# A change to a kernel

A Trainium2 kernel in Tile. Each change is traced through the code before it is run; then its result is given, and at the end why.

## The inputs

From the reference program:

~~~python
D_MODEL = 1024
BATCH = 1
SEQ = 1024
DEPTH = 1
FOX_HEADS = 8
FOX_HEAD_DIM = 128
FOX_WIDTH = FOX_HEADS * FOX_HEAD_DIM
FOX_BLOCK = 128
GDN_HEADS = 8
GDN_HEAD_K = 128
GDN_HEAD_V = 128
GDN_K_WIDTH = GDN_HEADS * GDN_HEAD_K
GDN_V_WIDTH = GDN_HEADS * GDN_HEAD_V
GDN_CONV = 4
GDN_CONV_CH = 2 * GDN_K_WIDTH + GDN_V_WIDTH
GDN_CHUNK = 64
D_FF = 2816
FFN_CONV = 3
EPS = 1e-6
IN_SIZES = (FOX_WIDTH, FOX_WIDTH, FOX_WIDTH, FOX_HEADS,
            GDN_K_WIDTH, GDN_K_WIDTH, GDN_V_WIDTH, GDN_HEADS, GDN_HEADS, GDN_V_WIDTH,
            D_MODEL, D_MODEL)
D_IN = sum(IN_SIZES)
kernel_name = "fox_gdn_parallel_hybrid_convffn"
_drawn_inputs = setup_inputs
def setup_inputs(seed: int = 0) -> dict:
    key = jax.random.key(seed)
    ks = jax.random.split(key, 20)
    L, D = DEPTH, D_MODEL
    nrm = jax.random.normal
    x = nrm(ks[0], (BATCH, SEQ, D), jnp.float32)
    norm_mix = 1.0 + 0.05 * nrm(ks[1], (L, D), jnp.float32)
    w_in = nrm(ks[2], (L, D, D_IN), jnp.float32) * D ** -0.5
    fox_f_bias = 3.0 + 0.5 * nrm(ks[3], (L, FOX_HEADS), jnp.float32)
    gdn_conv_w = nrm(ks[4], (L, GDN_CONV, GDN_CONV_CH), jnp.float32) * GDN_CONV ** -0.5
    gdn_a_log = jnp.log(jax.random.uniform(ks[5], (L, GDN_HEADS), jnp.float32, 1.0, 16.0))
    dt = jnp.exp(jax.random.uniform(ks[6], (L, GDN_HEADS), jnp.float32, math.log(1e-3), math.log(1e-1)))
    gdn_dt_bias = dt + jnp.log(-jnp.expm1(-dt))
    gdn_norm = 1.0 + 0.05 * nrm(ks[7], (L, GDN_HEAD_V), jnp.float32)
    w_branch_fox = nrm(ks[8], (L, FOX_WIDTH, D), jnp.float32) * FOX_WIDTH ** -0.5
    w_branch_gdn = nrm(ks[9], (L, GDN_V_WIDTH, D), jnp.float32) * GDN_V_WIDTH ** -0.5
    w_out = nrm(ks[10], (L, D, D), jnp.float32) * D ** -0.5
    norm_ffn = 1.0 + 0.05 * nrm(ks[11], (L, D), jnp.float32)
    w_up = nrm(ks[12], (L, D, 2 * D_FF), jnp.float32) * D ** -0.5
    ffn_conv_w = nrm(ks[13], (L, FFN_CONV, 2 * D_FF), jnp.float32) * FFN_CONV ** -0.5
    w_down = nrm(ks[14], (L, D_FF, D), jnp.float32) * D_FF ** -0.5
    norm_final = 1.0 + 0.05 * nrm(ks[15], (D,), jnp.float32)
    return {"x": x, "norm_mix": norm_mix, "w_in": w_in, "fox_f_bias": fox_f_bias,
            "gdn_conv_w": gdn_conv_w, "gdn_a_log": gdn_a_log, "gdn_dt_bias": gdn_dt_bias,
            "gdn_norm": gdn_norm, "w_branch_fox": w_branch_fox, "w_branch_gdn": w_branch_gdn,
            "w_out": w_out, "norm_ffn": norm_ffn, "w_up": w_up, "ffn_conv_w": ffn_conv_w,
            "w_down": w_down, "norm_final": norm_final}
def setup_inputs(seed=0):
    import zlib
    import numpy as np
    out = dict(_drawn_inputs(seed))
    spreads = {}
    factors = {'gdn_norm': 3.276}
    for name, (base, spread) in spreads.items():
        noise = np.random.default_rng([zlib.crc32(name.encode()), seed]).standard_normal(out[name].shape)
        drawn = base * np.exp(spread * noise) if base else spread * noise
        out[name] = __import__('jax').numpy.asarray(drawn.astype(out[name].dtype))
    for name, factor in factors.items():
        out[name] = (out[name] * factor).astype(out[name].dtype)
    return out
~~~

## The kernel

This version passes the check below. Parts that the changes do not touch are left out, as marked.

~~~python
from contextlib import ExitStack
import numpy as np
import concourse.bass as bass
import concourse.tile as tile
from concourse import mybir
from concourse.masks import make_identity
F32 = mybir.dt.float32
F32R = mybir.dt.float32r
AF = mybir.ActivationFunctionType
ALU = mybir.AluOpType
AX = mybir.AxisListType
PSUM = bass.MemoryType.PSUM
DRAM = bass.MemoryType.DRAM
P = 128
S = 1024
D = 1024
KD = D // P
NT = S // P
H = 8
NB = S // P
# ... lines 21 to 25 left out
VGW = 262
QSCALE = 128.0 ** -0.5
def take(gen, n):
    for _ in range(n):
        if next(gen, DONE) is DONE:
            return False
    return True
def run(gen):
    while True:
        try:
            next(gen)
        except StopIteration as e:
            return e.value
def finish(gen):
    for _ in gen:
        pass
DONE = object()
class Block:
    def __init__(self, tc, a, out, dbg=None):
        self.tc, self.nc, self.a, self.out, self.dbg = tc, tc.nc, a, out, dbg or {}
# ... lines 46 to 48 left out
    def split(self, hi, lo, src, lo_eng=None):
        nc = self.nc
        nc.scalar.copy(hi, src)
        (lo_eng or nc.vector).tensor_tensor(lo, src, hi.bitcast(F32), ALU.subtract)
    def operand(self, src, lo_eng=None):
        oh = self.wt.tile([P, 512], F32R, tag="oh", bufs=4, name="oh")
        ol = self.wt.tile([P, 512], F32R, tag="ol", bufs=4, name="ol")
        self.split(oh, ol, src, lo_eng or self.nc.gpsimd)
        return oh, ol
    def wload(self, src):
        wr = self.st.tile([P, 1024], F32, tag="wr", bufs=3, name="wr")
        self.nc.sync.dma_start(wr, src)
        return wr
# ... lines 62 to 70 stand in the diff
            for lhs, act, first, last in ((w_h, ah, True, False), (w_h, al, False, False), (w_l, ah, False, True)):
                for j in range(2):
                    sl = slice(j * 512, (j + 1) * 512)
                    nc.tensor.matmul(ps[:, sl], lhs, act[:, k, sl],
                                     start=(first and k == 0), stop=(last and k == KD - 1))
                    yield
        return ps
    def block_product(self, ps, w, b, first):
        (w_h, w_l), (b_h, b_l) = w, b
        for k in range(4):
            sl = slice(k * P, (k + 1) * P)
            for i, (lhs, rhs) in enumerate(((w_h, b_h), (w_h, b_l), (w_l, b_h))):
                self.nc.tensor.matmul(ps, lhs[:, sl], rhs[:, k, :], start=(first and k == 0 and i == 0),
# ... lines 84 to 87 left out
    def strassen_lead(self, jobs, blk):
        banks = [self.bank() for _ in range(2 * len(jobs))]
        lead = list(zip(banks, banks[len(jobs):]))
        for job, (b, a) in zip(jobs, lead):
            w1 = self.wload(job[0])
            yield from self.block_product(a, self.operand(w1[:, 0:512]), blk["11"], True)
            yield from self.block_product(b, self.operand(w1[:, 512:1024]), blk["21"], True)
        return lead
    def strassen(self, jobs, blk, lead=(), pace=1):
# ... lines 97 to 103 left out
        def operands(i, job):
            w1, w2 = self.wload(job[0]), self.wload(job[1])
            a11, a12, a21, a22 = w1[:, 0:512], w1[:, 512:1024], w2[:, 0:512], w2[:, 512:1024]
            if i >= len(lead):
                yield self.operand(a11)
                yield self.operand(a12)
            s1 = comb(a21, a22, ALU.add)
            s2 = comb(s1, a11, ALU.subtract)
            s3 = comb(a11, a21, ALU.subtract)
            s4 = comb(a12, s2, ALU.subtract)
            for t in (s3, s1, s2, a22, s4):
                yield self.operand(t)
        def lookahead(n):
            queue = []
            for i, job in enumerate(jobs):
                for o in operands(i, job):
                    queue.append(o)
                    if len(queue) > n:
                        yield queue.pop(0)
            yield from queue
        def temp(tag):
            return sx.tile([P, 512], F32, tag=tag, bufs=1, name=tag)
        left, right = slice(0, 512), slice(512, 1024)
        ops = lookahead(2)
        rest = []
        def advance():
            n = pace
            while n and rest:
# ... lines 132 to 135 left out
        for i, (_, _, done) in enumerate(jobs):
            c1 = sx.tile([P, S], F32, tag="c", bufs=self.nc_, name="c1")
            if i < len(lead):
                b, a = lead[i]
            else:
                b, a = bank(), bank()
                yield from product(a, next(ops), blk["11"], True)
# ... lines 143 to 145 left out
            if i >= len(lead):
                yield from product(b, next(ops), blk["21"], True)
            v.tensor_tensor(c1[:, left], b, p1, ALU.add)
            advance()
            d = bank()
            yield from product(d, next(ops), blk["t3"], True)
# ... lines 152 to 155 left out
            yield from product(c, next(ops), blk["t1"], True)
            advance()
            yield from product(a, next(ops), blk["t2"], False)
# ... lines 159 to 161 left out
            v.tensor_tensor(u5, c, u, ALU.add)
            c2 = sx.tile([P, S], F32, tag="c", bufs=self.nc_, name="c2")
            v.tensor_tensor(c2[:, right], p7, u5, ALU.add)
            advance()
            yield from product(d, next(ops), blk["t4"], False)
            v.tensor_tensor(c2[:, left], d, u, ALU.add)
            rest.append(done(1, c2))
            advance()
            e = bank()
            yield from product(e, next(ops), blk["22"], True)
            v.tensor_tensor(c1[:, right], e, u5, ALU.add)
            rest.append(done(0, c1))
            advance()
        for r in rest:
            finish(r)
    def blocks(self, pool, names):
        return {n: tuple(pool.tile([P, 4, 512], F32R, name=f"b{n}{x}") for x in "hl") for n in names}
    def block_sums(self, blk, x12, x22, sl, pool):
# ... lines 180 to 182 left out
        def put(n, t):
            self.split(blk[n][0][:, :, sl], blk[n][1][:, :, sl], t, g)
# ... lines 185 to 198 left out
        v.tensor_tensor(t4, t4, part("21", 1), ALU.add)
# ... lines 200 to 202 left out
    def rsqrt(self, out, x, mul, add):
        nc = self.nc
        nc.gpsimd.tensor_scalar(out, x, float(mul), float(add), op0=ALU.mult, op1=ALU.add)
# ... lines 206 to 209 left out
        elif n > 1:
            nh = nh.to_broadcast([out.shape[0], n])
        nc.gpsimd.tensor_tensor(out, out, nh, ALU.pow)
    def run(self):
        tc = self.tc
        def pool(stack, name, **kw):
            return stack.enter_context(tc.tile_pool(name=name, bufs=1, reuse_waits="tile", **kw))
        with ExitStack() as ctx:
            self.cp = ctx.enter_context(tc.tile_pool(name="const", bufs=1))
            self.dr = ctx.enter_context(tc.tile_pool(name="scratch", bufs=1, space=DRAM))
            self.constants()
            ctx.enter_context(tc.manual_schedule(engines={mybir.EngineType.PE}))
            psum, left, right = ExitStack(), ExitStack(), ExitStack()
            def banks(small, mm=0):
                psum.close()
# ... lines 225 to 227 left out
                    self.mm = pool(psum, "ps_mm", space=PSUM)
            banks(8)
            blk = self.blocks(pool(right, "hn", side="right"), ("11", "21", "22"))
            blk = self.head_in(blk, right)
            banks(3, 5)
            self.st = pool(right, "stream", side="right")
            self.wt = pool(right, "weights", side="right")
            self.sx = pool(right, "sums", side="right")
            self.nc_ = 2
            self.project(blk, lambda: pool(left, "fox_in"))
            right.close()
            banks(3)
# ... lines 240 to 256 stand in the diff
            self.sx = pool(left, "sums2")
            self.nc_ = 3
            self.ffn_up(pool(left, "up"), jobs, blk, lead)
            left.close()
            right.close()
            psum.close()
            self.mm = pool(psum, "ps_mm3", space=PSUM)
            self.ffn_down()
            psum.close()
    def constants(self):
        nc, a, cp = self.nc, self.a, self.cp
# ... lines 268 to 278 left out
    def parameters(self):
        nc, a, cp = self.nc, self.a, self.cp
        def load(name, shape, src):
            t = cp.tile(shape, F32, name=name)
            nc.sync.dma_start(t, src)
            return t
        self.nm = load("nm", [P, KD], a["norm_mix"])
        yield
        self.nf = load("nf", [P, KD], a["norm_ffn"])
        self.cw = load("cw", [P, 24, 4], a["gdn_conv_w"])
        self.fw = load("fw", [P, 2 * KF, 3], a["ffn_conv_w"])
        self.fb = load("fb", [P, H], a["fox_f_bias"].partition_broadcast(P))
        self.al = load("al", [P, H], a["gdn_a_log"].partition_broadcast(P))
        self.db = load("db", [P, H], a["gdn_dt_bias"].partition_broadcast(P))
# ... lines 293 to 303 left out
    def head_in(self, blk, right):
        tc, nc, a = self.tc, self.nc, self.a
        self.vd = self.dr.tile([S, D], F32, name="vd")
        self.sm = self.cp.tile([P, NT, 24], F32, name="sm")
        with tc.tile_pool(name="hin", bufs=1) as pool, ExitStack() as px:
            xp = px.enter_context(tc.tile_pool(name="xin", bufs=1))
            blk = dict(blk, **self.blocks(pool, ("12",)))
            def part(k, t):
                hi, lo = blk[f"{k // 4 + 1}{t // 4 + 1}"]
                sl = slice(t % 4 * P, (t % 4 + 1) * P)
                return hi[:, k % 4, sl], lo[:, k % 4, sl]
            def wgroup(g, eng):
                wh = pool.tile([P, KD * VGW], F32R, tag="vwh", bufs=2, name="vwh")
                wl = pool.tile([P, KD * VGW], F32R, tag="vwl", bufs=2, name="vwl")
                for q in range(4):
                    sl = slice(q * 2 * VGW, (q + 1) * 2 * VGW)
                    wr = pool.tile([P, 2 * VGW], F32, tag="vwr", bufs=4, name="vwr")
                    nc.sync.dma_start(wr, a["w_tok"][g][:, sl])
                    self.split(wh[:, sl], wl[:, sl], wr, eng)
                return wh, wl
            def rows(g, t, wh, wl):
                ps = self.small()
                o = ps[:, 0:VGW]
                for k in range(KD):
# ... lines 328 to 331 left out
                    nc.tensor.matmul(o, lo, w_h, start=False, stop=(k == KD - 1))
# ... lines 333 to 340 left out
            def columns(xn, t):
                tsl = slice(t % 4 * P, (t % 4 + 1) * P)
                for g in range(2):
# ... lines 344 to 351 left out
                    self.split(hi[:, :, tsl], lo[:, :, tsl], tmp)
            def whole(n, sl):
                t = pool.tile([P, 4, P], F32, tag="tw", bufs=2, name="tw")
                hi, lo = blk[n]
                nc.gpsimd.tensor_tensor(t, hi[:, :, sl].bitcast(F32), lo[:, :, sl].bitcast(F32), ALU.add)
                return t
            for t in range(NT):
                xt = xp.tile([P, D], F32, tag="x", bufs=3, name="xt")
                nc.sync.dma_start(xt, a["x"][t * P:(t + 1) * P, :])
                if t == 0:
                    params = self.parameters()
                    take(params, 1)
# ... lines 364 to 366 left out
                elif t == 2:
                    finish(params)
# ... lines 369 to 372 left out
            px.close()
            blk.update(self.blocks(right.enter_context(tc.tile_pool(name="hnt", bufs=1, side="right", reuse_waits="tile")),
                                   ("t1", "t2", "t3", "t4")))
            scalars = self.scalars()
            for g in range(1, NVG):
                w = wgroup(g, nc.gpsimd)
                take(scalars, 1)
                for t in range(NT):
                    rows(g, t, *w)
                    if t % 4 == 2 and g < 3:
                        sl = slice((2 * (g - 1) + t // 4) * P, (2 * (g - 1) + t // 4 + 1) * P)
                        self.block_sums(blk, whole("12", sl), whole("22", sl), sl, pool)
        return {k: v for k, v in blk.items() if k != "12"}
    def scalars(self):
        tc, nc = self.tc, self.nc
        cp = self.cp
        def tl(name, h=H):
# ... lines 390 to 393 left out
        def bc(x, h=H):
            return x.unsqueeze(2).to_broadcast([P, h, NT])
        v = nc.vector
        self.gc, self.egc, self.ngc = tl("gc"), tl("egc"), tl("ngc")
        self.dkl, self.egl, self.beta = tl("dkl"), tl("egl"), tl("beta")
        self.rows_d = self.dr.tile([2 * H * NT, P], F32, name="rows")
        with tc.tile_pool(name="scal", bufs=1) as pool:
            def tw(name):
                return pool.tile([P, 2 * H, NT], F32, name=name)
            z, az, e, u, l, d = (tw(n) for n in ("z", "az", "e", "u", "l", "d"))
            v.tensor_tensor(z[:, 0:H], col(1), bc(self.db), ALU.add)
            v.scalar_tensor_tensor(z[:, H:], col(0), -1.0, bc(self.fb), op0=ALU.mult, op1=ALU.subtract)
            v.scalar_tensor_tensor(az, z, -1.0, z, op0=ALU.mult, op1=ALU.max)
            nc.scalar.activation(e, az, AF.Exp, scale=-1.0)
            v.tensor_scalar(u, e, 1.0, None, op0=ALU.add)
            nc.scalar.activation(l, u, AF.Ln)
            v.tensor_scalar(d, u, -1.0, None, op0=ALU.add)
# ... lines 411 to 413 left out
            v.tensor_tensor(l, l, d, ALU.add)
            v.scalar_tensor_tensor(l, z, 0.0, l, op0=ALU.max, op1=ALU.add)
            coef = pool.tile([P, 2 * H], F32, name="coef")
            nc.gpsimd.memset(coef, -1.0)
            nc.scalar.activation(coef[:, 0:H], self.al, AF.Exp)
            v.tensor_scalar(coef[:, 0:H], coef[:, 0:H], -1.0, None, op0=ALU.mult)
            g = tw("g")
            v.tensor_tensor(g, l, bc(coef, 2 * H), ALU.mult)
# ... lines 422 to 432 left out
            for t in range(1, NT):
                v.tensor_tensor(carry[:, :, t:t + 1], carry[:, :, t - 1:t], tot[:, H:, t - 1:t], ALU.add)
            rt = tw("rt")
            v.tensor_copy(rt[:, 0:H], cum[:, 0:H])
            v.scalar_tensor_tensor(rt[:, H:], cum[:, H:], -1.0, carry, op0=ALU.mult, op1=ALU.subtract)
            v.tensor_copy(self.gc, cum[:, 0:H])
            v.tensor_scalar(self.ngc, self.gc, -1.0, None, op0=ALU.mult)
            nc.scalar.activation(self.egc, self.gc, AF.Exp)
            v.tensor_tensor(self.dkl, tot[:, 0:H], self.gc, ALU.subtract)
            nc.scalar.activation(self.dkl, self.dkl, AF.Exp)
            nc.scalar.activation(self.egl, tot[:, 0:H], AF.Exp)
            nc.scalar.activation(self.beta, col(2), AF.Exp, scale=-1.0)
            v.tensor_scalar(self.beta, self.beta, 1.0, None, op0=ALU.add)
# ... lines 446 to 454 left out
    def row(self, pool, i, tag, bufs, tiles=slice(0, NT)):
# ... lines 456 to 459 left out
    def project(self, blk, fox_pool):
        tc, nc, a = self.tc, self.nc, self.a
        dr, cp = self.dr, self.cp
        def spill(name, n=H):
            return [dr.tile([P, S], F32, name=f"{name}{h}") for h in range(n)]
# ... lines 465 to 467 left out
        self.gt_d = spill("gtd", 2 * KD)
        rk, self.rq, self.brk, self.brk2, self.kbn = (
            cp.tile([P, H, NB], F32, name=n) for n in ("rk", "rq", "brk", "brk2", "kbn"))
        gs = ExitStack()
        pool = gs.enter_context(tc.tile_pool(name="gin", bufs=1, reuse_waits="tile"))
        halves = (slice(0, 512), slice(512, 1024))
        def tanh_half(src, sl, pool, tag):
            th = pool.tile([P, 512], F32, tag=tag, bufs=2 if tag == "th" else 4, name="th")
            nc.scalar.activation(th, src[:, sl], AF.Tanh, scale=0.5)
            return th
        def conv(i, h):
            def gen(_, c):
                w = self.cw[:, i * H + h]
                r = pool.tile([P, S], F32, tag="r", bufs=4, name="r")
                nc.scalar.activation(r, c, AF.Copy, scale=w[:, 3:4])
                yield
                for s in (1, 2, 3):
                    nc.vector.scalar_tensor_tensor(r[:, s:], c[:, :S - s], w[:, 3 - s:4 - s], r[:, s:],
                                                   op0=ALU.mult, op1=ALU.add)
# ... lines 487 to 489 left out
                for t, sl in zip(th, halves):
                    nc.vector.scalar_tensor_tensor(r[:, sl], t, 1.0, r[:, sl], op0=ALU.add, op1=ALU.mult)
                tiles[i, h] = r
                if all((j, h) in tiles for j in range(3)):
                    queue.append(products(h))
# ... lines 495 to 500 left out
        def gate(e):
            def gen(_, c):
                nc.scalar.activation(c, c, AF.Tanh, scale=0.5)
                nc.sync.dma_start(self.gt_d[e], c)
                yield
            return gen
        def gz(h):
            def gen(_, c):
                th = [tanh_half(c, sl, self.sx, "ws") for sl in halves]
                yield
                for t, sl in zip(th, halves):
                    nc.vector.scalar_tensor_tensor(c[:, sl], t, 1.0, c[:, sl], op0=ALU.add, op1=ALU.mult)
                nc.sync.dma_start(self.gz_d[h], c)
            return gen
        def products(h):
            qT, kT, vT = (tiles.pop((i, h)) for i in range(3))
            nc.sync.dma_start(self.kT_d[h], kT)
            gr = [self.row(pool, h, "gr", 2, slice(4 * g, 4 * g + 4)) for g in range(2)]
            def tok(src, g, dst, ssum):
                ps = self.small()
                for j in range(4):
                    n = 4 * g + j
                    nc.tensor.transpose(ps[:, j * P:(j + 1) * P], src[:, n * P:(n + 1) * P], self.ident)
# ... lines 524 to 527 left out
                if ssum is not None:
                    sq = pool.tile([P, P], F32, tag="sq", bufs=1, name="sq")
                    for j in range(4):
                        sl = slice(j * P, (j + 1) * P)
# ... lines 532 to 544 left out
            def inner(src, dst):
                for g in range(2):
                    ps = self.small()
                    for j in range(4):
                        sl = slice((4 * g + j) * P, (4 * g + j + 1) * P)
                        nc.tensor.matmul(ps[:, j * P:(j + 1) * P], kT[:, sl], src[:, sl], start=True, stop=True)
# ... lines 551 to 568 left out
            yield from inner(qT, self.aq_d)
# ... lines 570 to 573 left out
            yield from inner(kT, self.at_d)
            self.rsqrt(rk[:, h], sums[1], 1.0, 4 * EPS)
        def factors():
            v = nc.vector
            v.tensor_scalar(self.rq, self.rq, QSCALE, None, op0=ALU.mult)
            v.tensor_tensor(self.brk, self.beta, rk, ALU.mult)
            v.tensor_tensor(self.brk2, self.brk, rk, ALU.mult)
            v.scalar_tensor_tensor(self.kbn, self.brk2, -1.0, self.egc, op0=ALU.mult, op1=ALU.mult)
            v.tensor_scalar(self.brk, self.brk, 0.5, None, op0=ALU.mult)
        tiles, queue = {}, []
        chunks = [(a["w_gdn"][i * H + h], conv(i, h)) for h in range(H) for i in range(3)]
        for h in range(H):
            chunks += [(a["w_fox"][h], spilled(self.q_d[h])), (a["w_fox"][H + h], spilled(self.k_d[h]))]
        chunks += [(a["w_gate"][e], gate(e)) for e in range(2 * KD)]
        chunks += [(a["w_gz"][h], gz(h)) for h in range(H)]
        jobs = [(w1, w2, lambda i, c, d=(d1, d2): d[i](i, c))
                for (w1, d1), (w2, d2) in zip(chunks[::2], chunks[1::2])]
        heads, wait, inv, fox, left = 0, 36, None, None, len(jobs) * 84
        with ExitStack() as ix:
            for i, _ in enumerate(self.strassen(jobs, blk, pace=3)):
                left -= 1
                if heads < H:
                    if not queue:
                        wait = 36
                    elif wait:
                        wait -= 1
                    elif next(queue[0], DONE) is DONE:
# ... lines 601 to 605 left out
                elif inv is None:
                    gs.close()
                    factors()
                    inv = self.inverse(ix.enter_context(tc.tile_pool(name="inv", bufs=1, reuse_waits="tile")))
                elif fox is None:
                    if i % 20 == 19 and not take(inv, 1):
                        ix.close()
                        fox = self.fox_first(fox_pool())
                elif left < 130 and left % 20 == 0:
                    take(fox, 1)
            finish(fox)
# ... lines 617 to 623 left out
    def inverse(self, ip):
        tc, nc, dr = self.tc, self.nc, self.dr
        Q = 64
        nt = ip.tile([P, Q, Q], F32, name="invn")
        y = ip.tile([P, Q, Q], F32, name="invy")
        br = ip.tile([P, Q], F32, name="invb")
# ... lines 630 to 633 left out
        self.brh = self.cp.tile([Q, H, NB], F32, name="brh")
        yield
        ps = self.small()
# ... lines 637 to 643 left out
        for s in range(2):
            nc.sync.dma_start(br[s * Q:(s + 1) * Q, :], self.br_d[:, s * Q:(s + 1) * Q])
            for h in range(H):
                src = self.at_d[h].rearrange("m (n c) -> n m c", n=NB)
                nc.sync.dma_start(nt[s * Q + h * NB:s * Q + (h + 1) * NB, :, :],
                                  src[:, s * Q:(s + 1) * Q, s * Q:(s + 1) * Q])
# ... lines 650 to 652 left out
        for r in range(4):
            yield
            sl = slice(16 * r, 16 * r + 16)
            nc.vector.tensor_tensor(nt[:, sl], nt[:, sl], br.unsqueeze(1).to_broadcast([P, 16, Q]), ALU.mult)
        yield
        for m in range(Q - 1):
            n, w = m + 1, Q - 1 - m
            cuts = (0, n) if n * w <= 512 else (0, n // 2, n)
            for i0, i1 in zip(cuts, cuts[1:]):
# ... lines 662 to 666 left out
                nc.vector.tensor_tensor(y[:, i0:i1, n:Q], y[:, i0:i1, n:Q], tv, ALU.add)
            yield
        nc.sync.dma_start(self.y_d, y)
        for r in range(4):
            sl = slice(16 * r, 16 * r + 16)
# ... lines 672 to 675 left out
    def fox_load(self, dst, src):
        self.nc.sync.dma_start(dst.bitcast(F32), src)
# ... lines 678 to 683 left out
    def fox_key(self):
        self.split(self.kh, self.kl, self.kl.bitcast(F32), self.nc.gpsimd)
    def fox_values(self):
        raw = self.vl.bitcast(F32)
        self.nc.gpsimd.tensor_copy(self.vf, raw[:, 3::4, :])
        self.split(self.vh, self.vl, raw, self.nc.gpsimd)
    def fox_bias(self, h):
        nc = self.nc
        nc.sync.dma_start(self.cr, self.rows_d[(H + h) * NT:(H + h + 1) * NT, :].rearrange("t c -> (t c)")
# ... lines 693 to 697 left out
    def fox_first(self, pool):
        self.qh, self.ql, self.kh, self.kl = (pool.tile([P, S], F32R, name=n) for n in ("qh", "ql", "kh", "kl"))
        self.cr, self.cd = (pool.tile([P, S], F32, name=n) for n in ("cr", "cd"))
        self.vh, self.vl = (pool.tile([P, NT, P], F32R, name=n) for n in ("vh", "vl"))
        self.vf = pool.tile([P, 2, P], F32, name="vf")
        self.fox_load(self.ql, self.q_d[0])
        self.fox_load(self.kl, self.k_d[0])
        self.fox_bias(0)
        self.fox_load_values(0)
        yield
        self.fox_query()
        yield
        self.fox_key()
        yield
        self.fox_values()
    def fox(self, pool):
        nc, a = self.nc, self.a
# ... lines 715 to 721 stand in the diff
                p = pool.tile([P, n], F32, tag=f"p{t}", name=f"p{t}")
                mx = pool.tile([P, 4], F32, tag="mx", bufs=4, name="mx")
                top = NEG
                for lo in range(0, n, w):
                    sp = self.small()
                    sl = slice(lo, lo + max(w, 2 * P))
                    o = sp[:, 0:sl.stop - lo]
                    nc.tensor.matmul(o, qh[:, tsl], kh[:, sl], start=True, stop=False)
                    nc.tensor.matmul(o, qh[:, tsl], kl[:, sl], start=False, stop=False)
                    nc.tensor.matmul(o, ql[:, tsl], kh[:, sl], start=False, stop=True)
                    for c0, c1, src in ((lo, min(lo + w, t * P), cr), (max(lo, t * P), lo + w, cd)):
                        if c0 >= c1:
                            continue
                        i = (c0 > lo) + 2 * (lo > 0)
                        nc.vector.tensor_tensor_reduce(p[:, c0:c1], sp[:, c0 - lo:c1 - lo], src[:, c0:c1], 1.0, top,
                                                       ALU.add, ALU.max, mx[:, i:i + 1])
                        top = mx[:, i:i + 1]
                    yield
                mm = pool.tile([P, 2], F32, tag="mm", bufs=4, name="mm")
# ... lines 741 to 747 stand in the diff
                pts.append(p)
            def attend(h, half, pts):
                yps = self.ms.tile([P, 512], F32, tag="ya", bufs=1, name="ya")
                last = 4 * half + 3
                queue = []
                def product():
                    j, off, ops = queue.pop(0)
                    for i, (v, p) in enumerate(ops):
                        nc.tensor.matmul(yps[:, off:], v, p[:, off:] if j < last else p,
                                         start=(j == 0 and i == 0), stop=(j == last))
                for j in range(last + 1):
                    t0 = max(j, 4 * half)
                    off = (t0 - 4 * half) * P
                    tp = self.small()
                    for t in range(t0, last + 1):
                        o = (t - 4 * half) * P
                        nc.tensor.transpose(tp[:, o:o + P], pts[t][:, j * P:(j + 1) * P], self.ident)
                    if j < last:
                        ph = pool.tile([P, 512], F32R, tag="ph", bufs=3, name="ph")
                        pl = pool.tile([P, 512], F32R, tag="pl", bufs=3, name="pl")
                        self.split(ph[:, off:], pl[:, off:], tp[:, off:])
                        queue.append((j, off, ((vh[:, j, :], ph), (vh[:, j, :], pl), (vl[:, j, :], ph))))
                    else:
                        pf = pool.tile([P, P], F32, tag="pf", bufs=2, name="pf")
                        nc.scalar.copy(pf, tp[:, off:])
                        queue.append((j, off, ((vf[:, half, :], pf),)))
                    if j >= 2:
                        product()
                    yield
                product()
                yield
                product()
                ye = pool.tile([P, 512], F32, tag="ye", bufs=1, name="ye")
                nc.scalar.copy(ye, yps)
                nc.sync.dma_start(self.yf_d[h][:, half * 512:(half + 1) * 512], ye)
# ... lines 783 to 789 stand in the diff
                    for i, _ in enumerate(attend(h, half, pts)):
                        if h + 1 < H and half == 0:
                            if i == 0:
                                self.fox_load(ql, self.q_d[h + 1])
                                self.fox_load(kl, self.k_d[h + 1])
                                self.fox_bias(h + 1)
                        elif h + 1 < H:
                            if i == 0:
                                self.fox_query()
                            elif i == 3:
                                self.fox_key()
# ... lines 801 to 807 stand in the diff
        if True:
            def view(t):
                return t.rearrange("p (n c) -> p n c", n=NB)
            def prep(h):
                def ld(tag, src, bufs=3):
                    t = pool.tile([P, NB, P], F32, tag=tag, bufs=bufs, name=tag)
                    nc.sync.dma_start(t, view(src))
                    return t
                at = pool.tile([Q, NB, Q], F32, tag="sat", bufs=1, name="sat")
                nc.sync.dma_start(at, view(self.at_d[h])[0:Q, :, Q:P])
                x11 = pool.tile([Q, NB, Q], F32, tag="sx1", bufs=1, name="sx1")
                nc.sync.dma_start(x11, self.x_d[h * NB:(h + 1) * NB].rearrange("n m j -> m n j"))
                x22 = pool.tile([Q, NB, Q], F32, tag="sx2", bufs=1, name="sx2")
                y22 = self.y_d[Q + h * NB:Q + (h + 1) * NB].rearrange("n i c -> i n c")
                nc.sync.dma_start(x22, y22)
                xt = pool.tile([P, NB, P], F32, tag="sxt", bufs=3, name="sxt")
                nc.gpsimd.memset(xt[Q:P, :, 0:Q], 0.0)
                nc.sync.dma_start(xt[0:Q, :, 0:Q], self.y_d[h * NB:(h + 1) * NB].rearrange("n i c -> i n c"))
                nc.sync.dma_start(xt[Q:P, :, Q:P], y22)
                kt = ld("skt", self.kt_d[h])
                kT = ld("skT", self.kT_d[h])
                vb = ld("svt", self.vt_d[h])
                aq = ld("saq", self.aq_d[h])
# ... lines 831 to 838 stand in the diff
                    nc.tensor.matmul(ps[0:Q, n * Q:(n + 1) * Q], at[:, n, :], x11[:, n, :], start=True, stop=True)
                u1 = pool.tile([Q, NB, Q], F32, tag="su1", bufs=1, name="su1")
                nc.vector.tensor_tensor(u1, ps[0:Q].rearrange("p (n c) -> p n c", n=NB), bc(self.brh, Q), ALU.mult)
                yield
                ps = self.small()
                for n in range(NB):
                    nc.tensor.matmul(ps[0:Q, n * Q:(n + 1) * Q], u1[:, n, :], x22[:, n, :], start=True, stop=True)
                nc.vector.tensor_scalar(xt[0:Q, :, Q:P], ps[0:Q].rearrange("p (n c) -> p n c", n=NB), -1.0, None,
                                        op0=ALU.mult)
                ready[h] = (xt, kt, kT, vb, aq, qd)
                yield
            def scan(h):
                xt, kt, kT, vb, aq, qd = ready.pop(h)
                o = self.so.tile([P, NB, P], F32, tag="so", bufs=3, name="so")
                sumo = self.so.tile([P, NB], F32, tag="sumo", bufs=3, name="sumo")
                st = None
                for n in range(NB):
                    us = self.ms.tile([P, 512], F32, tag="us", bufs=2, name="us")
                    r = vb[:, n, :]
                    if n:
                        nc.tensor.matmul(us[:, 0:P], kT[:, n, :], st, start=True, stop=True)
                        r = pool.tile([P, P], F32, tag="sr", bufs=4, name="sr")
                        nc.vector.scalar_tensor_tensor(r, us[:, 0:P], self.kbn[:, h, n:n + 1], vb[:, n, :],
                                                       op0=ALU.mult, op1=ALU.add)
# ... lines 863 to 867 left out
                    if n:
                        nc.tensor.matmul(op[:, 0:P], qd[:, n, :], st, start=True, stop=False)
                    yield
                    if n < NB - 1:
                        nc.tensor.matmul(us[:, 2 * P:3 * P], kt[:, n, :], u, start=True, stop=True)
                        s2 = pool.tile([P, P], F32, tag="ss", bufs=6, name="ss")
                        if n:
                            nc.vector.scalar_tensor_tensor(s2, st, self.egl[:, h, n:n + 1], us[:, 2 * P:3 * P],
                                                           op0=ALU.mult, op1=ALU.add)
                        else:
                            nc.vector.tensor_copy(s2, us[:, 2 * P:3 * P])
                        st = s2
# ... lines 880 to 885 left out
            def columns(h):
                o, sumo = outs.pop(h)
                gz = self.so.tile([P, S], F32, tag="sgz", bufs=1, name="sgz")
# ... lines 889 to 891 left out
                rs = self.so.tile([P, NB], F32, tag="srs", bufs=2, name="srs")
# ... lines 893 to 898 left out
                for g in range(2):
                    ps = self.small()
                    for j in range(4):
                        nc.tensor.transpose(ps[:, j * P:(j + 1) * P], o[:, 4 * g + j, :], self.ident)
                    y = self.so.tile([P, 512], F32, tag="yge", bufs=2, name="yge")
                    sl = slice(g * 512, (g + 1) * 512)
                    nc.vector.scalar_tensor_tensor(y, ps, self.gn[:, 0:1], gz[:, sl], op0=ALU.mult, op1=ALU.mult)
                    nc.sync.dma_start(self.yg_d[h][:, sl], y)
                    yield
            outs, ready, preps = {}, {}, {}
            def stream(s):
                prev = iter(())
                for h in range(s, H, 2):
                    finish(preps.pop(h))
                    for i, _ in enumerate(scan(h)):
                        if i in (2, 9, 12):
                            take(prev, 1)
                        if h + 2 < H and i in (13, 18, 21):
                            if i == 13:
                                preps[h + 2] = prep(h + 2)
                            take(preps[h + 2], 1)
                        yield
                    finish(prev)
                    prev = columns(h)
# ... lines 923 to 980 stand in the diff
            tsl = slice(i * P, (i + 1) * P)
            for lhs, part, first, last in ((yh, 0, True, False), (yh, 1, False, False), (yl, 0, False, True)):
                for j in range(2):
                    nc.tensor.matmul(o[j], lhs[:, tsl], w[j][part],
                                     start=(first and k == 0), stop=(last and k == nk - 1))
            yield
    def mix_out(self, blk, z0, t_pool):
        tc, nc, a = self.tc, self.nc, self.a
        self.h_d = [self.dr.tile([P, D], F32, name=f"hd{t}") for t in range(NT)]
        halves = (slice(0, 512), slice(512, 1024))
        with tc.tile_pool(name="mo", bufs=1, side="right", reuse_waits="tile") as pool:
            def products(t0, n, ps):
                for k in range(KD):
                    w = self.wsplit(a["w_out"][k], nc.vector)
                    yh = pool.tile([P, 3 * P], F32R, tag="yh", bufs=2, name="yh")
                    yl = pool.tile([P, 3 * P], F32R, tag="yl", bufs=2, name="yl")
                    for c0, c1, src in ((t0, min(t0 + n, 4), self.z[0]), (max(t0, 4), t0 + n, self.z[1])):
                        if c0 < c1:
                            sl, zl = slice((c0 - t0) * P, (c1 - t0) * P), slice(c0 % 4 * P, (c0 % 4 + c1 - c0) * P)
                            self.split(yh[:, sl], yl[:, sl], src[k][:, zl])
                    yield from self.rows_product(ps, k, KD, w, yh, yl)
# ... lines 1002 to 1014 left out
            def rows(t, ps, ht):
                for j, sl in enumerate(halves):
                    nc.vector.scalar_tensor_tensor(ht[:, sl], ps[j], 0.5, ht[:, sl], op0=ALU.mult, op1=ALU.add)
                nc.sync.dma_start(self.h_d[t], ht)
                xn = self.norm_rows(ht, pool, "h")
                tsl = slice(t % 4 * P, (t % 4 + 1) * P)
                def put(n, tmp):
                    self.split(blk[n][0][:, :, tsl], blk[n][1][:, :, tsl], tmp)
                def steps():
# ... lines 1024 to 1033 left out
                return steps()
            rest = []
            for t0, n in ((0, 3), (3, 3), (6, 2)):
# ... lines 1037 to 1042 left out
                for r in rest:
                    finish(r)
                if t0 == 3:
                    z0.close()
# ... lines 1047 to 1049 left out
            first = self.strassen_lead(jobs[:2], blk)
            take(first, 16)
            for r in rest:
                take(r, 1)
                take(first, 8)
                finish(r)
            lead = run(first)
            return jobs, lead
    def ffn_up(self, pool, jobs, blk, lead):
# ... lines 1059 to 1061 left out
        def done(f):
            acc = {}
            def conv(i, c):
                w = fw[:, 2 * f + i]
                t = acc[i] = pool.tile([P, S], F32, tag="fa", bufs=4, name="fa")
                nc.scalar.activation(t, c, AF.Copy, scale=w[:, 2:3])
                yield
                for s in (1, 2):
                    nc.vector.scalar_tensor_tensor(t[:, s:], c[:, :S - s], w[:, 2 - s:3 - s], t[:, s:],
                                                   op0=ALU.mult, op1=ALU.add)
# ... lines 1072 to 1078 left out
        finish(self.strassen([(*job, done(f)) for f, job in enumerate(jobs)], blk, lead))
    def ffn_down(self):
        tc, nc, a = self.tc, self.nc, self.a
        with tc.tile_pool(name="down", bufs=1, reuse_waits="tile") as pool:
            nfin = pool.tile([P, D], F32, name="nfin")
            nc.scalar.dma_start(nfin, a["norm_final"].partition_broadcast(P))
            for t0 in (0, 4):
                ps = [[self.mm.tile([P, 512], F32, tag="mm", bufs=8, name="mm") for _ in range(2)] for _ in range(4)]
                for k in range(KF):
                    w = self.wsplit(a["w_down"][k])
# ... lines 1089 to 1092 left out
                    self.split(yh, yl, hr)
                    finish(self.rows_product(ps, k, KF, w, yh, yl))
                for i in range(4):
# ... lines 1096 to 1098 left out
                    for j in range(2):
                        sl = slice(j * 512, (j + 1) * 512)
                        nc.vector.tensor_tensor(ht[:, sl], ps[i][j], ht[:, sl], ALU.add)
# ... lines 1102 to 1109 left out
def layout(inputs):
    a = {k: np.asarray(v) for k, v in inputs.items()}
    cut = np.cumsum([0, D, D, D, H, D, D, D, H, H, D, D, D])
# ... lines 1113 to 1119 left out
    per = lambda v, n: v.reshape(n, P).T
    fcw = a["ffn_conv_w"][0].reshape(3, 2, KF, P).transpose(3, 2, 1, 0).reshape(P, 2 * KF, 3)
    r = {
        "x": a["x"][0],
        "w_tok": tok.reshape(KD, P, NVG, VGW).transpose(2, 1, 0, 3).reshape(NVG, P, KD * VGW),
# ... lines 1125 to 1128 left out
        "w_branch": np.concatenate([chunks(a["w_branch_fox"][0]), chunks(a["w_branch_gdn"][0])]),
        "w_out": a["w_out"][0].reshape(KD, P, D),
        "w_up": up.reshape(2, KF, P, D).transpose(1, 0, 2, 3).reshape(2 * KF, P, D),
        "w_down": a["w_down"][0].reshape(KF, P, D),
        "norm_mix": per(a["norm_mix"][0], KD),
        "norm_ffn": per(a["norm_ffn"][0], KD),
# ... lines 1135 to 1143 left out
def kernel(**inputs):
    import concourse.bacc as bacc
    from concourse.bass_utils import run_bass_kernel_spmd
# ... lines 1147 to 1151 left out
    out = nc.dram_tensor("out_0_dram", (S, D), F32, kind="ExternalOutput").ap()
    with tile.TileContext(nc) as tc:
        Block(tc, aps, out).run()
    r = run_bass_kernel_spmd(nc, [arrays], core_ids=[0])
    return r.results[0]["out_0_dram"].reshape(1, S, D)
~~~

## The check

Each version is built for the chip and then run in the instruction-level simulator with its race detector on. The run must end, and the outputs must be finite and agree with the reference within bounds. A version can fail by a data race, a semaphore race, a deadlock, NaN or inf, wrong values, a read of memory that it has not written, or a refusal by the build. The simulator fills memory that was never written with NaN and refuses most reads of bytes that still belong to an earlier tile. Tile gives a tile its slot at its first write; tiles of one tag take their slots in the order in which the code first writes them, while other ready work may be reordered; a deadlock over slots is found when the kernel is built.

## Change 1, to the kernel above

~~~diff
--- before.py
+++ after.py
@@ -62,9 +62,9 @@
     def wsplit(self, src, lo_eng=None):
         wr = self.wload(src)
         return [self.operand(wr[:, 512 * i:512 * (i + 1)], lo_eng) for i in range(2)]
-    def dense(self, src, ah, al):
+    def dense(self, src, ah, al, w=None):
         nc = self.nc
-        w = self.wsplit(src)
+        w = w or self.wsplit(src)
         ps = self.mm.tile([P, 1024], F32, tag="mm2", bufs=self.nmm, name="mm")
         for k in range(KD):
             w_h, w_l = (t[:, (k % 4) * P:(k % 4 + 1) * P] for t in w[k // 4])
@@ -240,17 +240,20 @@
             self.st = pool(ctx, "stream2", side="right")
             so, sc = ExitStack(), ExitStack()
             self.so = pool(so, "so", side="right")
-            self.mix(pool(left, "fox"), pool(sc, "scan", side="right"))
+            zs, bs = ExitStack(), ExitStack()
+            self.z = []
+            def merge_pools():
+                left.close()
+                self.wt = pool(ctx, "weights2")
+                for half, stack in ((1, left), (0, zs)):
+                    zp = pool(stack, f"z{half}")
+                    self.z.insert(0, [zp.tile([P, 512], F32, name=f"z{half}{e}") for e in range(KD)])
+                self.merge_first(pool(bs, "br"))
+            self.mix(pool(left, "fox"), pool(sc, "scan", side="right"), merge_pools)
             sc.close()
-            left.close()
-            self.wt = pool(ctx, "weights2")
             banks(4, 2)
-            self.z = []
-            for half in (1, 0):
-                zs = ExitStack() if half == 0 else left
-                zp = pool(zs, f"z{half}")
-                self.z.insert(0, [zp.tile([P, 512], F32, name=f"z{half}{e}") for e in range(KD)])
             self.merge(so)
+            bs.close()
             banks(2, 6)
             blk = self.blocks(pool(right, "hn2", side="right"), ("11", "21", "22"))
             jobs, lead = self.mix_out(blk, zs, lambda: pool(left, "hn2t"))
@@ -715,7 +718,7 @@
         if True:
             qh, ql, kh, kl, cr, cd, vh, vl, vf = (
                 self.qh, self.ql, self.kh, self.kl, self.cr, self.cd, self.vh, self.vl, self.vf)
-            def probs(t, pts):
+            def probs(h, t, pts):
                 n = (t + 1) * P
                 tsl = slice(t * P, n)
                 w = n if t < 4 else n // 2
@@ -741,7 +744,7 @@
                 nc.vector.tensor_scalar(mm[:, 0:1], top, -1.0, None, op0=ALU.mult)
                 nc.scalar.activation(p, p, AF.Exp, bias=mm[:, 0:1], accum_out=mm[:, 1:2])
                 nc.vector.reciprocal(mm[:, 1:2], mm[:, 1:2])
-                if t < 4:
+                if t < 4 or h == 0:
                     nc.scalar.activation(p, p, AF.Copy, scale=mm[:, 1:2])
                 else:
                     nc.gpsimd.tensor_tensor(p, p, mm[:, 1:2].to_broadcast([P, n]), ALU.mult)
@@ -783,7 +786,7 @@
             for h in range(H):
                 pts = []
                 for t in range(NT):
-                    yield from probs(t, pts)
+                    yield from probs(h, t, pts)
                     if t == 3 and h:
                         self.fox_values()
                 for half in range(2):
@@ -801,7 +804,7 @@
                         yield
                 if h + 1 < H:
                     self.fox_load_values(h + 1)
-    def mix(self, fp, pool):
+    def mix(self, fp, pool, before_last):
         tc, nc, a = self.tc, self.nc, self.a
         Q = 64
         self.yf_d, self.yg_d = ([self.dr.tile([P, S], F32, name=f"{n}{h}") for h in range(H)] for n in ("yfd", "ygd"))
@@ -831,8 +834,9 @@
                 qd = ld("sqd", self.qd_d[h])
                 def bc(x, n=P):
                     return x[:, h, :].unsqueeze(2).to_broadcast([x.shape[0], NB, n])
-                nc.gpsimd.tensor_tensor(vb, vb, bc(self.brk), ALU.mult)
-                nc.gpsimd.tensor_tensor(kt, kt, bc(self.dkl), ALU.mult)
+                eng = nc.gpsimd if h > 1 else nc.vector
+                eng.tensor_tensor(vb, vb, bc(self.brk), ALU.mult)
+                eng.tensor_tensor(kt, kt, bc(self.dkl), ALU.mult)
                 yield
                 ps = self.small()
                 for n in range(NB):
@@ -923,58 +927,64 @@
                 self.last.append(prev)
             self.last = []
             fox = self.fox(fp)
-            streams = [stream(0), stream(1)]
-            i = 0
-            while take(fox, 1):
+            streams, steps = [stream(0), stream(1)], [0, 0]
+            first = (12, 36)
+            for i in range(26 * H):
+                take(fox, 1)
                 if i in (0, 16):
                     preps[i // 16] = prep(i // 16)
                     take(preps[i // 16], 1)
-                if 10 <= i < 34:
-                    take(streams[0], i % 2)
-                elif i >= 34:
-                    take(streams[i % 2], 1)
-                i += 1
+                for s in range(2):
+                    due = (i + 1 - first[s]) * 93 // (26 * H - first[s])
+                    while steps[s] < due:
+                        take(streams[s], 1)
+                        steps[s] += 1
+            finish(fox)
+            before_last()
             for s in streams:
                 finish(s)
             for c in self.last:
                 take(c, 1)
+    def branch_operands(self, br):
+        nc, pool, parts = self.nc, self.br, {}
+        def get(k):
+            if k not in parts:
+                r = self.st.tile([P, S], F32, tag="wr", bufs=3, name="yr")
+                nc.sync.dma_start(r, (self.yf_d, self.yg_d)[br][k])
+                parts[k] = tuple(pool.tile([P, S], F32R, tag=n, bufs=KD + 1, name=n) for n in ("bh", "bl"))
+                self.split(*parts[k], r)
+            return parts[k]
+        class Part:
+            def __init__(self, i):
+                self.i = i
+            def __getitem__(self, key):
+                return get(key[1])[self.i][:, key[2]]
+        return Part(0), Part(1)
+    def merge_first(self, pool):
+        self.br = pool
+        self.br_weights = self.wsplit(self.a["w_branch"][0])
+        self.br_parts = self.branch_operands(0)
+        self.br_parts[0][:, 0, :]
     def merge(self, so):
-        tc, nc, a = self.tc, self.nc, self.a
-        with tc.tile_pool(name="br", bufs=1, reuse_waits="tile") as pool:
-            def operands(br):
-                parts = {}
-                def get(k):
-                    if k not in parts:
-                        r = self.st.tile([P, S], F32, tag="wr", bufs=3, name="yr")
-                        nc.sync.dma_start(r, (self.yf_d, self.yg_d)[br][k])
-                        parts[k] = tuple(pool.tile([P, S], F32R, tag=n, bufs=KD + 1, name=n) for n in ("bh", "bl"))
-                        self.split(*parts[k], r)
-                    return parts[k]
-                class Part:
-                    def __init__(self, i):
-                        self.i = i
-                    def __getitem__(self, key):
-                        return get(key[1])[self.i][:, key[2]]
-                return Part(0), Part(1)
-            for br in range(2):
-                bh, bl = operands(br)
-                for e in range(KD):
-                    g = pool.tile([P, S], F32, tag="g", bufs=2, name="g")
-                    nc.sync.dma_start(g, self.gt_d[8 * br + e])
-                    ps = run(self.dense(a["w_branch"][8 * br + e], bh, bl))
-                    if self.last:
-                        for c in self.last:
-                            finish(c)
-                        self.last = None
-                        so.close()
-                    for j in range(2):
-                        z, sl = self.z[j][e], slice(j * 512, (j + 1) * 512)
-                        if br == 0:
-                            nc.vector.scalar_tensor_tensor(z, g[:, sl], 1.0, ps[:, sl], op0=ALU.add, op1=ALU.mult)
-                        else:
-                            nc.vector.scalar_tensor_tensor(g[:, sl], g[:, sl], 1.0, ps[:, sl],
-                                                           op0=ALU.add, op1=ALU.mult)
-                            nc.gpsimd.tensor_tensor(z, z, g[:, sl], ALU.add)
+        nc, a, pool = self.nc, self.a, self.br
+        for br in range(2):
+            bh, bl = self.branch_operands(br) if br else self.br_parts
+            for e in range(KD):
+                g = pool.tile([P, S], F32, tag="g", bufs=2, name="g")
+                nc.sync.dma_start(g, self.gt_d[8 * br + e])
+                ps = run(self.dense(a["w_branch"][8 * br + e], bh, bl, None if br or e else self.br_weights))
+                if self.last:
+                    for c in self.last:
+                        finish(c)
+                    self.last = None
+                    so.close()
+                for j in range(2):
+                    z, sl = self.z[j][e], slice(j * 512, (j + 1) * 512)
+                    if br == 0:
+                        nc.vector.scalar_tensor_tensor(z, g[:, sl], 1.0, ps[:, sl], op0=ALU.add, op1=ALU.mult)
+                    else:
+                        nc.vector.scalar_tensor_tensor(g[:, sl], g[:, sl], 1.0, ps[:, sl], op0=ALU.add, op1=ALU.mult)
+                        nc.gpsimd.tensor_tensor(z, z, g[:, sl], ALU.add)
     def rows_product(self, ps, k, nk, w, yh, yl):
         nc = self.nc
         for i, o in enumerate(ps):
~~~

### Trace

1. The hunks in order.
   - `dense`: takes optional ready weights `w`.
   - `run`: `left.close()`, `weights2`, `z1`, `z0` and the new `br` pool move into `merge_pools`, called inside `mix`; `sc.close()` now follows them; `bs.close()` follows `merge`.
   - `probs`: takes `h`; for `h == 0` every row scaling of `p` goes to the scalar engine.
   - `mix`: takes `before_last`.
   - `prep`: for heads 0 and 1, `vb` and `kt` are scaled by the vector engine, tags `svt` and `skt`.
   - Stream loop: 26*H fixed trips with a `due` count per stream, then `finish(fox)`, `before_last()`, and the streams' remainder.
   - `branch_operands`, `merge_first`: tags `wr`, `oh`, `ol`, `bh`, `bl`.
   - `merge`: same arithmetic, pool taken from `self.br`.

2. `dense`: `w = w or self.wsplit(src)`. `wsplit` returns a list of two (oh, ol) pairs, which is truthy, so `merge_first`'s list is used only at `br == 0, e == 0` through `None if br or e else self.br_weights`. Source `a["w_branch"][0]` equals index 8*0+0. The two halves occupy 2 of 4 slots in `oh` and in `ol`. The next `wsplit` takes the other two, and the third set reuses the first after its matmuls. No slot cycle appears there.

3. Fox trip count: does the fixed 208 match the generator? Per head, `probs` yields once for t = 0..3 (w = n) and twice for t = 4..7: 4 + 8 = 12. `attend` half 0 gives 4 + 1 = 5 yields, half 1 gives 8 + 1 = 9. That is 26, times 8 is 208. The code after the last yield runs in `finish(fox)`, so the last `ye` and its store to `yf_d` are issued before `before_last()`.

4. Stream pacing. Stream 0: `due = (i+1-12)*93//196`, negative or zero until i = 14, where 3*93//196 = 1. `preps[0]` exists from i = 0. Stream 1: divisor 172, first step at i = 37 (2*93//172 = 1); `preps[1]` exists from i = 16. A middle trip, i = 109: stream 0 is due 98*93//196 = 46, stream 1 is due 74*93//172 = 40. At i = 207 both are due 93. `take` on an exhausted generator only returns False, and `finish(s)` takes any remainder. `finish(preps.pop(h))` runs before `scan(h)`, so `ready[h]` is filled. The left-out yields of `scan` do not affect this, except how much remains.

5. Engine moves. `eng.tensor_tensor(vb, vb, bc(self.brk), ALU.mult)` on the vector engine reads two SBUF tensors starting at partition 0: legal. `nc.scalar.activation(p, p, AF.Copy, scale=mm[:, 1:2])` is the form already used for t < 4, and a [P,1] scale is permitted. Tile tracks both accesses, and DMA, compute and transposes keep their dependencies on the tile. Nothing is lost here.

6. New reads in `merge_first`. `self.br_parts[0][:, 0, :]` calls `get(0)`: a `wr` tile is loaded from `yf_d[0]`, stored by fox head 0 in both halves, and split into `bh`, `bl`. `key[1]` is 0 and `key[2]` a full slice, so the shape is legal. `self.wt` is assigned two lines before. The later `get(0)` finds key 0 in `parts`. `yg_d` is read only for br = 1, after `finish(c)` at the first product. The order of writer and reader stands.

7. Pool lifetimes are the next question: which pools are open together once `before_last()` has run? `left.close()` releases the fox pools. `sc` is not closed there: `sc.close()` comes after `self.mix(...)` returns. Formerly `sc.close()` preceded `weights2`, `z` and `br`. So the scan pool now coexists with all three, plus `so` and `stream2`.

8. Scan pool, bytes per partition. A [P, 8, 128] F32 tile is 4096. `ld` has `bufs=3` and five shown users `skt`, `skT`, `svt`, `saq`, `sqd`: 5*3*4 = 60 KiB. `sxt` 3*4 = 12. `sat`, `sx1`, `sx2`, `su1` are 2 KiB each: 8. `sr` 4*0.5 = 2, `ss` 6*0.5 = 3. Shown sum 85 KiB; left-out tags can only add.

9. Other right pools: `stream2` has `wr` at 3*4 = 12. `so` has `so` 12, `sgz` 4, `yge` 2*2 = 4, at least 20 in all. The right side is then at least 117 KiB.

10. Left pools: `weights2` has `oh` and `ol`, 4*2 KiB each: 16. `z1` and `z0`: 8*2 KiB each: 32. `br`: `bh` and `bl` at `bufs=KD + 1` = 9 slots of 4 KiB: 72, and `g` 2*4 = 8. That is 128 KiB, or 120 when `g` is left out because its first use follows `sc.close()`.

11. Total: 117 + 120 = 237 KiB without `g`, 245 with it, before `const`. The Trainium skill's SBUF page gives 224 KiB active per partition and about 208 KiB usable after the descriptor scratch. The excess is at least 29 KiB over usable, and 13 KiB over the physical size.

12. Could the total be a miscount? The former peak in `mix` was: `fox_in` 16 + 8 + 8 + 1 = 33, fox shown tags 18 + 12 + 1 + 2 = 33 and a little, right 117, about 183 plus `const`: fits. The former merge: 128 + 12 + 20 = 160: fits. Both agree with the limit, so only the new overlap breaks it. The remaining escape is reservation per used slot: `merge_first` touches just one `bh`/`bl` pair before `sc.close()`. But a tag owns `bufs` slots of its pool, and pools on a side are stacked by open scope; delayed first writes pick among those slots and do not shrink the reservation. `reuse_waits="tile"` concerns waits on memory of closed pools, and `sc` is open.

13. PSUM: `merge_first` issues no matmul, and `banks(4, 2)` still runs after `mix`, so banks are unaffected. `merge`'s `so.close()` still comes after `finish(c)`, with `sc` already closed above it.

14. Weighing: data flow, trip counts, operands and slots close. The space overlap is independent of schedule and would be met first, at the build, when the scan pool and the `bh`/`bl` slots must both be placed. The forecast is a refusal for lack of SBUF space; doubt remains only over how lazily the builder reserves a tag's slots.

Verdict before the run: the build refuses it (chance of passing: 23 in 100).

### Result

The version was refused by the build.

~~~text
ValueError: Not enough space for pool "br" with 80 kb per partition, max_allocated=0 in MemoryType.SB. There was 33.5625 kb per partition left
  Pool allocated at kernel.py:216
  line 1164, in kernel: Block(tc, aps, out).run()
  line 217, in run: with ExitStack() as ctx:
~~~

## Trying a fix

Steps 7 to 11 found it: pool "br" asks for the 80 kb of step 10, and 33.5625 kb remain beside the open scan pool. Only 8 kb are needed before `sc.close()`; a small pool for that pair keeps the early work, and the rest can open afterwards.

~~~diff
--- before.py
+++ after.py
@@ -249,8 +249,9 @@
                     zp = pool(stack, f"z{half}")
                     self.z.insert(0, [zp.tile([P, 512], F32, name=f"z{half}{e}") for e in range(KD)])
-                self.merge_first(pool(bs, "br"))
+                self.merge_first(pool(bs, "br0"))
             self.mix(pool(left, "fox"), pool(sc, "scan", side="right"), merge_pools)
             sc.close()
             banks(4, 2)
+            self.br = pool(bs, "br")
             self.merge(so)
             bs.close()
@@ -947,10 +948,11 @@
                 take(c, 1)
     def branch_operands(self, br):
-        nc, pool, parts = self.nc, self.br, {}
+        nc, parts = self.nc, {}
         def get(k):
             if k not in parts:
                 r = self.st.tile([P, S], F32, tag="wr", bufs=3, name="yr")
                 nc.sync.dma_start(r, (self.yf_d, self.yg_d)[br][k])
-                parts[k] = tuple(pool.tile([P, S], F32R, tag=n, bufs=KD + 1, name=n) for n in ("bh", "bl"))
+                bufs = 1 if br == 0 and k == 0 else KD + 1
+                parts[k] = tuple(self.br.tile([P, S], F32R, tag=n, bufs=bufs, name=n) for n in ("bh", "bl"))
                 self.split(*parts[k], r)
             return parts[k]
~~~

Pool "br0" holds one bh and one bl slot, 8 kb of the 33.5625 left. Closing scan returns at least 85 kb, so about 110 kb stand against the 80 of "br". Both pools close in reverse order through `bs`. The hidden risk is the new pacing: its streams draw level near the end, and tag `so` has three slots for possibly four live heads, which could deadlock the tensor engine's fixed order. Chance of passing: 66 in 100.

The patched version deadlocked.

~~~text
DeadlockException: Deadlock detected!
Tile sgz_9391 (needed by I-9392, InstDMACopy from kernel.py::894) is waiting for a slot of tag 'sgz' (without tag= or offset=, a tile's tag is its name) of pool 'so' (bufs=1); all of that tag's slots are held by sgz_9067.
Tile sxt_9772 (needed by I-9773, InstMemset from kernel.py::828) is waiting for a slot of tag 'sxt' (without tag= or offset=, a tile's tag is its name) of pool 'scan' (bufs=3); all of that tag's slots are held by sxt_8610, sxt_8967, sxt_9484.
Tile so_9307 (needed by I-9359, InstTensorCopy from kernel.py::886) is waiting for a slot of tag 'so' (without tag= or offset=, a tile's tag is its name) of pool 'so' (bufs=3); all of that tag's slots are held by so_8193, so_8532, so_8995.
[cut]
~~~

### A second try, on top of the first

The space fault is gone; a slot deadlock that it hid now shows. The new `due` rates, 93 steps over 196 and 172 trips, shrink stream 1's lag as trips pass. A head's `o` stays live until its `columns` runs, likely to trip `i == 12` of the stream's next `scan`. With the lag below that, a fourth `scan` writes `so_9307` while `so_8193`, `so_8532` and `so_8995` hold the slots. The tensor engine's fixed order puts that scan's matmuls before the oldest head's last transposes, so likely full PSUM banks stop both. `sgz_9391` likewise waits on `sgz_9067`; `sxt_9772` likely waits on a stalled scan. Two heads per stream need four `so` slots, and `sumo` gets as many; one `columns` per stream needs two `sgz`. This keeps the pacing.

~~~diff
--- before.py
+++ after.py
@@ -855,6 +855,6 @@
             def scan(h):
                 xt, kt, kT, vb, aq, qd = ready.pop(h)
-                o = self.so.tile([P, NB, P], F32, tag="so", bufs=3, name="so")
-                sumo = self.so.tile([P, NB], F32, tag="sumo", bufs=3, name="sumo")
+                o = self.so.tile([P, NB, P], F32, tag="so", bufs=4, name="so")
+                sumo = self.so.tile([P, NB], F32, tag="sumo", bufs=4, name="sumo")
                 st = None
                 for n in range(NB):
@@ -891,5 +891,5 @@
             def columns(h):
                 o, sumo = outs.pop(h)
-                gz = self.so.tile([P, S], F32, tag="sgz", bufs=1, name="sgz")
+                gz = self.so.tile([P, S], F32, tag="sgz", bufs=2, name="sgz")
                 nc.sync.dma_start(gz, self.gz_d[h])
                 f = self.rq[:, h, :]
~~~

With four `so` slots a scan waits only for the head two back in its own stream, whose `columns` has already been issued; `sgz` gets the same rule. The pool grows by a little over 8 kb, inside the roughly 25 kb left beside "br0". The remaining risk is the three `sxt` and load slots: near the end `prep(7)` needs `scan(4)` finished and the margin is only a few steps. Left-out tags with one slot could also bind. Chance of passing: 66 in 100.

The patched version passed the check.

The passing run confirms that the slot deadlock is gone; each raised count was not tested alone, and the patched version was not run on a chip. The patch cures both faults for the check. It gives up a little over 8 kb more of space and keeps the early operands and the pacing. That full PSUM banks close the cycle, and that `sxt` stalls only as a consequence, rested on left-out lines.

## Why change 1 failed

A pool is charged in full when it opens, with every tag at its `bufs`; the first build message shows this. Before the change `br` opened in `merge`, after `sc.close()`, so the `scan` pool's space was free.

The second fault has its own rule: a tag needs as many slots as tiles of it are live together in program order, whenever an engine with a fixed order has to pass work that waits for the later tile's slot, directly or through other full tags, to reach the earlier tile's last use. Formerly stream 1 kept its distance behind stream 0, since both advanced on alternate trips. The `due` rates let it catch up, which three `so` slots and one `sgz` slot did not allow.

On a chip. The build refuses this version, so no program exists and nothing reaches a chip.

The trace in hindsight. The forecast was right for the first fault. Steps 7 to 12 decided it: `sc` still open when `br` is placed.

Step 10 is false in "120 when `g` is left out because its first use follows `sc.close()`": the message charges the pool 80 kb, so `g` counts and the left side is 128. Step 11's 237 falls with it; its 245 stands. Against about 208 usable, 245 is 37 over; the message's shortfall is 46.4375, leaving about 9.4 for constants and tags not counted.

Step 6 says `self.wt` is assigned "two lines before"; it is four.

Step 12's claim that slots are reserved whatever is written first was reasoned, not shown; the result settles it.

The trace missed a second fault. Step 4 computed what each stream is due but did not compare the lag between them with the life of `so` and `sgz` tiles. Step 14's "trip counts, operands and slots close" is therefore false for slots. Its 46 against 40 at i = 109, and 93 against 93 at i = 207, already show the lag shrinking.

To carry over. When a change opens a pool earlier, list every pool whose `close()` now comes later than that opening, and charge the new pool its full size, all tags times `bufs`, including tags first written after those closes. When it also changes the pace of interleaved streams, recount the live tiles of each shared tag at every lag that they now reach; here the count for `so` and `sgz` is highest where the lag is smallest.
